# A change to a kernel

A Trainium2 kernel in raw Bass. Each change is traced through the code before it is run; then its result is given, and at the end why.

## The inputs

From the reference program:

~~~python
D_MODEL = 1024
BATCH = 1
SEQ = 512
DEPTH = 1
DEC_BATCH = 8
DEC_SEQ = 1
PAST_LEN = 2048
PAGE_SIZE = 128
MLA_HEADS = 16
Q_LORA = 384
KV_LORA = 256
NOPE_DIM = 64
ROPE_DIM = 32
V_DIM = 64
ROPE_THETA = 10000.0
Q_BLOCK = 128
SM_SCALE = 1.0 / math.sqrt(NOPE_DIM + ROPE_DIM)
SSM_EXPAND = 2
D_INNER = SSM_EXPAND * D_MODEL
SSM_HEAD_DIM = 64
SSM_HEADS = D_INNER // SSM_HEAD_DIM
SSM_GROUPS = 8
HEADS_PER_GROUP = SSM_HEADS // SSM_GROUPS
D_STATE = 128
CONV_W = 4
CONV_DIM = D_INNER + 2 * SSM_GROUPS * D_STATE
SSD_CHUNK = 128
D_FF = 4 * D_MODEL
EPS = 1e-6
IN_SPLITS = (Q_LORA, KV_LORA, ROPE_DIM, D_INNER, CONV_DIM, SSM_HEADS, D_MODEL, D_MODEL)
D_IN_PROJ = sum(IN_SPLITS)
kernel_name = "hybrid_mla_ssd_gated_decode_step"
~~~

The reference program's inputs, by name, type and shape:

~~~text
x_prompt: float32 [1, 512, 1024]
x_sample: float32 [8, 1, 1024]
cache_kv_latent: float32 [1, 160, 128, 256]
cache_k_rope: float32 [1, 160, 128, 32]
state_ssm: float32 [1, 8, 32, 64, 128]
state_conv: float32 [1, 8, 3, 4096]
page_table: int32 [8, 16]
w_in: float32 [1, 1024, 8896]
g_pre_mix: float32 [1, 1024]
g_q: float32 [1, 384]
w_uq: float32 [1, 384, 16, 96]
g_kv: float32 [1, 256]
w_uk: float32 [1, 256, 16, 64]
w_uv: float32 [1, 256, 16, 64]
w_conv: float32 [1, 4, 4096]
b_conv: float32 [1, 4096]
dt_bias: float32 [1, 32]
a_log: float32 [1, 32]
d_skip: float32 [1, 32]
g_ssm: float32 [1, 2048]
w_br_attn: float32 [1, 1024, 1024]
w_br_ssm: float32 [1, 2048, 1024]
w_out: float32 [1, 1024, 1024]
g_post_mix: float32 [1, 1024]
g_pre_mlp: float32 [1, 1024]
w_up: float32 [1, 1024, 4096]
w_down: float32 [1, 4096, 1024]
g_post_mlp: float32 [1, 1024]
~~~

## The kernel

This version passes the check below. Parts that the changes do not touch are left out, as marked.

~~~python
import numpy as np
import concourse.bass as bass
from concourse import mybir
from contextlib import ExitStack
F32 = mybir.dt.float32
F32R = mybir.dt.float32r
I32 = mybir.dt.int32
ALU = mybir.AluOpType
ACT = mybir.ActivationFunctionType
AX = mybir.AxisListType
P = 128
D_MODEL, SEQ, NB = 1024, 512, 8
T = SEQ + NB
HALF = T // 2
PAST, PAGE = 2048, 128
HEADS, Q_LORA, KV_LORA, NOPE, ROPE, V_DIM = 16, 384, 256, 64, 32, 64
# ... lines 17 to 23 left out
CHUNK = 128
NCH = SEQ // CHUNK
KT = D_MODEL // P
TOKT = 65
N_PHYS = 160
PAGES = PAST // PAGE
RAWW = 3 + SEQ + 4 * NB
CONVW = RAWW - 3
SAMP0 = SEQ + 3
IN_LIN = ["x0", "x1", "b", "c", "z0", "z1"]
HEAD_LIN = ["uq0", "uq1", "uk", "uv", "ql", "bB", "bC"]
TAIL_LIN = ["bc"] + [f"s{m}" for m in range(8)]
FIRST_LIN = IN_LIN
STEADY_LIN = HEAD_LIN + ["sA0", "x0", "sA1", "x1", "sA2", "b", "sA3", "c", "z0", "z1"] + TAIL_LIN
LAST_LIN = HEAD_LIN + ["sA0", "sA1", "sA2", "sA3"] + TAIL_LIN
FIRST_CH = IN_LIN
STEADY_CH = ["UQ", "UKV"] + IN_LIN + ["SA", "SB"]
# ... lines 41 to 47 stand in the diff
LIN_E = LIN_OV + 1
LIN_F = LIN_E + KT
LIN_N = LIN_F + KT
LIN_G = LIN_N + 2
LIN_H = LIN_G + 8 * 12
CH_C = len(PRE_CH)
CH_D = CH_C + len(FIRST_CH) + 7 * len(STEADY_CH) + len(LAST_CH)
CH_OV = CH_D + 2 * NB
CH_E = CH_OV + 2
CH_F = CH_E + KT
# ... lines 58 to 64 stand in the diff
    def next(self):
        return Place(self.index + 1, 1 - self.slot, self.turn + self.slot)
def fixed(n):
    return Place(n, n % 2, n // 2)
def looped(base, per, i, k):
    return Place(i * per + (base + k), (base + k) % 2, i * (per // 2) + (base + k) // 2)
def c_place(base, first, steady, last, i, name):
    if isinstance(i, int) and i == 0:
        return fixed(base + first.index(name))
    start = base + len(first)
    if isinstance(i, int) and i == GROUPS:
        return fixed(start + 7 * len(steady) + last.index(name))
    return looped(start, len(steady), i - 1, steady.index(name))
# ... lines 78 to 81 left out
class Chain:
    def __init__(self, eng, sem):
        self.eng, self.sem, self.base, self.local, self.i, self.per = eng, sem, 0, 0, 0, 0
    def link(self, ins):
        self.local += 1
        ins.then_inc(self.sem, 1)
        self.eng.wait_ge(self.sem, self.i * self.per + (self.base + self.local))
    def enter(self, i, per):
        self.base += self.local
        self.local, self.i, self.per = 0, i, per
    def leave(self, trips):
        assert self.local == self.per, f"links per iteration: {self.local}, stated {self.per}"
        self.base += trips * self.per
        self.local, self.i, self.per = 0, 0, 0
SMALL = {}
ARENA = 16708
SEMAPHORES = """w_loaded0 w_loaded1 w_split w_used w_hi_done dve_chain act_chain lin_done lin_free
    x_in consts_in ones_set pe_gate sp_gate act_gate exp_alog sq_x stat_done rstd_diag norm_val norm_hi act_ready
    dt_raw kpe_ready lat_sq sp_ln cs_ready rows_tr rows_ready kv_val kv_out kpe_out arena_free
    hist_in conv_out raw_act conv_acc conv_tanh xc_ready qbd_hi_s q_ready k_act v_act
# ... lines 102 to 108 stand in the diff
    at = 0
    for name, n in (("gpre", 8), ("gq", 3), ("gkv", 2), ("gssm", 16), ("gpost", 8), ("gpremlp", 8),
                    ("gpostmlp", 8), ("dskip", 16), ("dtbias", 1), ("alog", 1), ("conv", 8 * 4 * 5)):
        SMALL[name] = (at, n)
        at += n
    return at
N_SMALL = _lay_small()
def build_layer(nc, d, o):
    ctx = ExitStack()
    with ctx:
        def sb(name, shape, dt=F32):
            return ctx.enter_context(nc.sbuf_tensor(name, shape, dt))
        def sem(name):
            return ctx.enter_context(nc.semaphore(name))
# ... lines 123 to 130 left out
        o_attn = sb("o_attn", [P, KT, SEQ])
# ... lines 132 to 136 left out
        ident = sb("ident", [P, P])
# ... lines 138 to 140 left out
        ones = sb("ones", [P, P])
# ... lines 142 to 146 left out
        dtx = sb("dtx", [P, 2, NB])
        ysum = sb("ysum", [P, NB])
        qlat = sb("qlat", [P, 2, NB, HEADS])
        qpe_s = sb("qpe_s", [P, NB, HEADS])
        kpe_s = sb("kpe_s", [P, NB])
        ckv_s = sb("ckv_s", [P, 2, NB])
        qlb = sb("qlb", [P, 2, HEADS])
        qpb = sb("qpb", [P, HEADS])
        olat = sb("olat", [P, 2, NB, HEADS])
        pages = sb("pages", [1, NB * PAGES], I32)
        st = sb("st", [P, 3, 8])
        diag_flat = sb("diag", [P, T])
        diag = diag_flat[:, :].rearrange("p (c t) -> p c t", c=8)
        snb = sb("snb", [P, 3])
        sm = sb("sm", [P, 8])
        sms = sb("sms", [P, 8])
        pnd = sb("pnd", [16, 16])
        pnb = sb("pnb", [P, 16])
# ... lines 165 to 167 left out
        def part(n, pat=None, **kw):
            v = arena[:, at[0]:at[0] + n]
            at[0] += n
            assert at[0] <= ARENA, at[0]
            return v.rearrange(pat, **kw) if pat else v
        x_sb = part(KT * T, "p (k t) -> p k t", k=KT)
        sq = part(KT * T, "p (k t) -> p k t", k=KT)
        lat = part(5 * T, "p (k t) -> p k t", k=5)
        dtw = part(5 * T, "p (k t) -> p k t", k=5)
        at[0] = 0
        raw = part(4 * RAWW, "p (k t) -> p k t", k=4)
        Kt = part(2 * T, "p (h t) -> p h t", h=2)
        xc = part(4 * CONVW, "p (k t) -> p k t", k=4)
        cacc_flat = part(2 * CONVW)
        cacc = cacc_flat.rearrange("p (k t) -> p k t", k=2)
        sqg = cacc_flat[:, 0:2 * T].rearrange("p (k t) -> p k t", k=2)
        sz = part(2 * T, "p (k t) -> p k t", k=2)
        yT = part(2 * T, "p (k t) -> p k t", k=2)
        state = part(256)
        sT = arena[:, at[0]:at[0] + 1024].rearrange("p (b n) -> p b n", b=NB)
        seg = part(512, "p (h l) -> p h l", h=HPG)
        ecs = part(512, "p (h l) -> p h l", h=HPG)
        rtmp = arena[:, at[0]:at[0] + T]
        Mt = part(512, "p (h l) -> p h l", h=HPG)
        Cx = part(512, "p (h l) -> p h l", h=HPG)
        xdt = part(256)
        xdte = part(256)
        Brow = part(128)
        V = part(512, "p (c v) -> p c v", c=NCH)
        Pq = part(1024, "p (u s) -> p u s", u=2)
        PT = part(512)
# ... lines 199 to 211 stand in the diff
        mix = part(KT * T, "p (k t) -> p k t", k=KT)
        sq2 = part(KT * T, "p (k t) -> p k t", k=KT)
        relu = part(2 * T + 68)[:, 68:].rearrange("p (k t) -> p k t", k=2)
        lin = ctx.enter_context(nc.psum_tensor("lin", [P, 2, 2, 512], F32))
        Pb = ctx.enter_context(nc.psum_tensor("Pb", [P, 4, 512], F32))
        def small_of(name, k=0):
            a, _ = SMALL[name]
            return small[:, bass.ds(k + a, 1)] if not isinstance(k, int) else small[:, a + k:a + k + 1]
        def lin_cols(pl, lo=0, hi=P):
            return lin[lo:hi, pl.slot, :, 0:HALF]
        def cols(ap2d):
            return ap2d.rearrange("p (a b) -> p a b", a=2)
        def at_g(ap3, g):
            if isinstance(g, int):
                return ap3[:, g, :]
            return ap3[:, bass.ds(g, 1), :].rearrange("p a b -> p (a b)")
# ... lines 228 to 233 left out
        S = {n: sem(n) for n in SEMAPHORES}
        block = ctx.enter_context(nc.Block())
        @block.sync
        def _(sp):
            def load_chunk(n, slot):
                sp.dma_start(w_stage[:, slot, :],
                             d["wall"][bass.ds(n, 1), :, :].rearrange("a p c -> p (a c)") if not isinstance(n, int)
                             else d["wall"][n, :, :]).then_inc(S[f"w_loaded{slot}"], 16)
            def next_chunk(n, slot):
                sp.wait_ge(S["w_split"], n - 1)
                load_chunk(n, slot)
            def stream(first, last):
                pairs = (last - first) // 2
                with sp.Fori(0, pairs) as i:
                    for j in range(2):
                        next_chunk(i * 2 + (first + j), (first + j) % 2)
                if (last - first) % 2:
                    next_chunk(last - 1, (last - 1) % 2)
            for k in range(4):
                sp.dma_start(x_sb[:, 2 * k:2 * k + 2, :], d["xT"][:, 2 * k:2 * k + 2, :]).then_inc(S["x_in"], 16)
            for dst, name in ((small, "small"), (ident, "ident"), (ropet, "ropet"), (amask, "amask"),
                              (smask, "smask"), (pages, "pages")):
                sp.dma_start(dst[:, :], d[name]).then_inc(S["consts_in"], 16)
            load_chunk(0, 0)
            load_chunk(1, 1)
            stream(2, CH_D + 2)
            sp.wait_ge(S["groups_over"], 3)
# ... lines 261 to 281 stand in the diff
                sp.dma_start(x2[:, 2 * k:2 * k + 2, :], d["xT"][:, 2 * k:2 * k + 2, :]).then_inc(S["x_again"], 16)
            stream(CH_F, N_CHUNKS)
            for k in range(KT):
                sp.wait_ge(S["y_val"], k + 1)
                sp.dma_start(o["yT"][:, k, :], mix[:, k, :]).then_inc(S["y_out"], 16)
            sp.wait_ge(S["y_out"], 16 * KT)
        @block.gpsimd
        def _(pool):
            with pool.Fori(0, N_CHUNKS // 2) as i:
                for j in range(2):
                    pool.wait_ge(S["w_hi_done"], i * 2 + (j + 1))
                    pool.tensor_tensor(w_lo[:, j, :], w_stage[:, j, :], w_hi[:, j, :].bitcast(F32), ALU.subtract
                                       ).then_inc(S["w_split"], 1)
        @block.tensor
        def _(pe):
            def free_slot(pl):
                if not isinstance(pl.index, int) or pl.index >= 2:
                    pe.wait_ge(S["lin_free"], pl.index - 1)
            def open_chunk(ch, first_matmul):
                if not isinstance(ch.index, int) or ch.index >= 1:
                    first_matmul.then_inc(S["w_used"], 1)
            def linear(pl, ch, offs, rhs, opens=True):
                if opens:
                    pe.wait_ge(S["w_split"], ch.index + 1)
                free_slot(pl)
                n = len(offs)
                first = True
                for k, (off, (rh, rl)) in enumerate(zip(offs, rhs)):
                    for w, r, p in ((w_hi, rh, 0), (w_hi, rl, 1), (w_lo, rh, 2)):
                        for hf in range(2):
                            mm = pe.matmul(lin[:, pl.slot, hf, 0:HALF], w[:, ch.slot, off:off + P],
                                           r[:, hf * HALF:(hf + 1) * HALF],
                                           start=(k == 0 and p == 0), stop=(k == n - 1 and p == 2))
                            if first and opens:
                                open_chunk(ch, mm)
                            first = False
                mm.then_inc(S["lin_done"], 1)
            def act_rhs(n=KT):
                return [(act_hi[:, k, :], act_lo[:, k, :]) for k in range(n)]
            def mid_rhs(a, n):
                return [(mid_hi[:, k, :], mid_lo[:, k, :]) for k in range(a, a + n)]
            def statistics(out, src, n):
                for c in range(8):
                    for k in range(n):
                        mm = pe.matmul(out[:, c:c + 1], src[:, k, TOKT * c:TOKT * (c + 1)], ones[:, 0:1],
                                       start=(k == 0), stop=(k == n - 1))
                return mm
            def broadcast_stat(pl):
                free_slot(pl)
                for hf in range(2):
                    mm = pe.matmul(lin[:, pl.slot, hf, 0:HALF], ones[0:TOKT, :], diag[0:TOKT, 4 * hf:4 * hf + 4, :],
                                   start=True, stop=True)
                mm.then_inc(S["lin_done"], 1)
            K8 = [k * P for k in range(KT)]
# ... lines 336 to 338 left out
            statistics(Pb[0:TOKT, 2, 0:8], sq, KT).then_inc(S["stat_done"], 1)
# ... lines 340 to 345 left out
            statistics(Pb[0:TOKT, 2, 8:16], sq[:, 0:3, :], 3).then_inc(S["stat_done"], 1)
            pe.wait_ge(S["lat_sq"], 5)
            statistics(Pb[0:TOKT, 0, 0:8], sq[:, 3:5, :], 2).then_inc(S["stat_done"], 1)
# ... lines 349 to 355 left out
            for c in range(NCH):
                tr = pe.transpose(Pb[:, 3, 128 + 32 * c:160 + 32 * c], dtw[0:32, 0, CHUNK * c:CHUNK * (c + 1)],
                                  ident[0:32, 0:32])
            tr.then_inc(S["rows_tr"], 1)
            def group(i):
# ... lines 361 to 378 left out
                def transposes(u):
                    q, pb = u % 4, u % 2
                    pe.wait_ge(S["prob_ready"], g * 8 + (u + 1))
                    for j in range(q + 1):
                        tr = pe.transpose(Pb[:, 2, j * P:(j + 1) * P], Pq[:, pb, j * P:(j + 1) * P], ident[:, :])
                    tr.then_inc(S["pt_done"], 1)
                def values(u):
                    h, q, pb = u // 4, u % 4, u % 2
                    pe.wait_ge(S["pt_ready"], g * 8 + (u + 1))
                    for j in range(q + 1):
                        mm = pe.matmul(Pb[64 * h:64 * h + 64, pb, 0:P], V[:, j, 64 * h:64 * h + 64],
                                       PT[:, j * P:(j + 1) * P], start=(j == 0), stop=(j == q))
                    mm.then_inc(S["pv_done"], 1)
                def scan_front(c):
# ... lines 393 to 399 left out
                    pe.matmul(lin[:, pl.slot, 1, 3 * P:4 * P], xc[:, 2, tok], xc[:, 3, tok],
                              start=True, stop=True).then_inc(S["lin_done"], 1)
# ... lines 402 to 419 left out
                free_slot(pl)
                for c in range(NCH):
                    for k in range(2):
# ... lines 423 to 426 left out
                        for n, (x, w) in enumerate(((a, wh), (a, wl), (b, wh))):
                            mm = pe.matmul(lin[:, pl.slot, 0, c * P:(c + 1) * P], x, w,
                                           start=(k == 0 and n == 0), stop=(k == 1 and n == 2))
                mm.then_inc(S["lin_done"], 1)
                pl = c_lin(i, "ql")
                free_slot(pl)
                pe.wait_ge(S["lin_free"], c_lin(i, "uq1").index + 1)
                for k in range(2):
                    out = lin[:, pl.slot, 0, 16 * k:16 * k + 16]
                    for n, (w, r) in enumerate(((w_hi, qbd_hi), (w_hi, qbd_lo), (w_lo, qbd_hi))):
                        mm = pe.matmul(out, w[:, ch.slot, 256 + k * P:384 + k * P], r[:, :],
                                       start=(n == 0), stop=(n == 2))
                mm.then_inc(S["lin_done"], 1)
                pe.wait_ge(S["sdm_ready"], g + 1)
                pe.matmul(Pb[:, 3, 0:64], ones[0:32, :], sdm[:, :, :], start=True, stop=True
                          ).then_inc(S["sdec_mm"], 1)
                pe.wait_ge(S["xc_ready"], g * 4 + 4)
                for name, k in (("bB", 2), ("bC", 3)):
                    pl = c_lin(i, name)
                    free_slot(pl)
                    for b in range(NB):
                        mm = pe.matmul(lin[:, pl.slot, b // 4, (b % 4) * P:(b % 4 + 1) * P],
                                       xc[:, k, SAMP0 + 4 * b:SAMP0 + 4 * b + 1].to_broadcast([P, P]), ident[:, :],
                                       start=True, stop=True)
                    mm.then_inc(S["lin_done"], 1)
                pe.wait_ge(S["q_ready"], g * 2 + 2)
                pe.wait_ge(S["lin_free"], c_lin(i, "uv").index + 1)
# ... lines 454 to 466 left out
                statistics(Pb[0:TOKT, 2, 0:8], sqg, 2).then_inc(S["g_stat"], 1)
                project("z0")
                project("z1")
                pe.wait_ge(S["g_diag"], g + 1)
                broadcast_stat(c_lin(i, "bc"))
                pe.wait_ge(S["g_ready"], g * 2 + 2)
                for m in range(8):
                    linear(c_lin(i, f"s{m}"), c_chunk(i, "SA" if m < 4 else "SB"),
                           [(m % 4) * P, 512 + (m % 4) * P], mid_rhs(5, 2), opens=(m % 4 == 0))
            group(0)
            with pe.Fori(1, GROUPS) as i:
                group(i)
# ... lines 479 to 525 stand in the diff
            for pr in range(8):
                ch = fixed(CH_OV + pr // 4)
                if pr % 4 == 0:
                    pe.wait_ge(S["w_split"], ch.index + 1)
                for k in range(2):
                    off = (pr % 4) * 256 + k * P
                    view = [x[:, k * P:(k + 1) * P].rearrange("p (b h) -> p b h", b=NB)[:, :, 2 * pr:2 * pr + 2]
                            for x in (olat_hi, olat_lo)]
                    for n, (w, r) in enumerate(((w_hi, view[0]), (w_hi, view[1]), (w_lo, view[0]))):
                        mm = pe.matmul(lin[:, pl.slot, 0, 16 * pr:16 * pr + 16], w[:, ch.slot, off:off + P], r,
                                       start=(k == 0 and n == 0), stop=(k == 1 and n == 2))
                        if pr % 4 == 0 and k == 0 and n == 0:
                            open_chunk(ch, mm)
            mm.then_inc(S["lin_done"], 1)
            pe.wait_ge(S["oa_ready"], KT)
            pe.wait_ge(S["ov_ready"], 2)
            with pe.Fori(0, KT // 2) as i:
                for j in range(2):
                    linear(looped(LIN_E, 2, i, j), looped(CH_E, 2, i, j), K8, mid_rhs(0, KT))
            pe.wait_ge(S["mg_ready"], KT)
            with pe.Fori(0, KT // 2) as i:
                for j in range(2):
                    linear(looped(LIN_F, 2, i, j), looped(CH_F, 2, i, j), K8, act_rhs())
            pe.wait_ge(S["mix_sq"], KT)
            statistics(Pb[0:TOKT, 0, 0:8], sq2, KT).then_inc(S["n_stat"], 1)
# ... lines 551 to 553 left out
            statistics(Pb[0:TOKT, 0, 8:16], sq2, KT).then_inc(S["n_stat"], 1)
# ... lines 555 to 557 left out
            def up(lin_at, ch_at):
                for j in range(4):
                    linear(lin_at(j), ch_at(j), K8, act_rhs())
            def down(lin_at, ch_at, blk_slot, blk):
                pe.wait_ge(S["f_ready"], blk * 4 + 4)
                for m in range(8):
                    linear(lin_at(m), ch_at(m // 2), [k * 256 + (m % 2) * P for k in range(4)],
                           mid_rhs(4 * blk_slot, 4), opens=(m % 2 == 0))
            up(lambda j: fixed(LIN_G + j), lambda j: fixed(CH_G + j))
            with pe.Fori(0, 3) as i:
                for j in range(2):
                    la, ca = LIN_G + 4 + 12 * j, CH_G + 4 + 8 * j
                    up(lambda k: looped(la, 24, i, k), lambda k: looped(ca, 16, i, k))
                    down(lambda k: looped(la + 4, 24, i, k), lambda k: looped(ca + 4, 16, i, k), j, i * 2 + j)
# ... lines 572 to 576 left out
            statistics(Pb[0:TOKT, 0, 0:8], sq2, KT).then_inc(S["n_stat"], 1)
# ... lines 578 to 580 left out
        def _(act):
            chain = Chain(act, S["act_chain"])
            def done(pl):
                act.wait_ge(S["lin_done"], pl.index + 1)
            def round_chunk(ch):
                act.wait_ge(S[f"w_loaded{ch.slot}"], ch.turn * 16 + 16)
                if not (isinstance(ch.index, int) and ch.index < 2):
                    act.wait_ge(S["w_used"], ch.index - 1)
                act.activation(w_hi[:, ch.slot, :], w_stage[:, ch.slot, :], ACT.Copy).then_inc(S["w_hi_done"], 1)
# ... lines 590 to 620 left out
            def group(i):
# ... lines 622 to 625 left out
                if has_in:
                    if has_rest:
                        act.wait_ge(S["xc_ready"], i * 4)
                        act.wait_ge(S["conv_out"], i * 16)
                        act.dma_start(raw[:, :, SAMP0:RAWW],
                                      hist[bass.ds(i, 1)].rearrange("a p k c -> p (a k) c")).then_inc(S["hist_in"], 16)
# ... lines 632 to 648 left out
                def finish_inputs():
# ... lines 650 to 654 left out
                    act.wait_ge(S["lin_free"], c_lin(i, "c").index + 1)
# ... lines 656 to 691 left out
                for u in range(8):
# ... lines 693 to 695 left out
                    if u % 2 == 0:
# ... lines 697 to 701 left out
                        act.activation(Brow[:, :], lin[:, pl.slot, 1, 256:384], ACT.Copy).then_inc(S["a_row"], 1)
# ... lines 703 to 708 left out
                    act.activation(PT[:, 0:(q + 1) * P], Pb[:, 2, 0:(q + 1) * P], ACT.Copy).then_inc(S["pt_ready"], 1)
                    act.wait_ge(S["pv_done"], g * 8 + (u + 1))
                    act.activation(at_g(o_attn[64 * h:64 * h + 64], g)[:, q * P:(q + 1) * P],
                                   Pb[64 * h:64 * h + 64, pb, 0:P], ACT.Copy).then_inc(S["o_ready"], 1)
                    if u == 1:
                        for t in range(2):
                            act.wait_ge(S["st_new"], g * 2 + (t + 1))
                            act.dma_start(o["stateT"][:, bass.ds(g * 4 + 2 * t, 2), :, :].rearrange(
                                "b h p n -> (h p) b n"), sS[:, t]).then_inc(S[f"st_out{t}"], 16)
                act.wait_ge(S["state_ready"], g * 4 + 4)
                act.dma_start(o["ssmT"][bass.ds(g, 1)].rearrange("a p c -> p (a c)"), state[:, :]
# ... lines 720 to 727 left out
                round_chunk(c_chunk(i, "SB"))
                if has_in:
                    finish_inputs()
                else:
                    round_chunk(c_chunk(i, "SB").next())
            group(0)
            with act.Fori(1, GROUPS) as i:
# ... lines 735 to 737 left out
            def load_rows(b):
                for j in range(PAGES):
                    page = act.value_load(pages[0:1, bass.ds(b * PAGES + j, 1)], min_val=0, max_val=N_PHYS - 1)
                    act.dma_start(kr[:, j, :], d["cache"][bass.ds(page, 1), :, 256:512].rearrange("a p c -> p (a c)")
                                  ).then_inc(S["pg_r"], 16)
            for k in range(KT):
                act.wait_ge(S["lin_done"], LIN_D)
                act.activation(mid_hi[:, k, 0:SEQ], o_attn[:, k, :], ACT.Copy).then_inc(S["oa_hi"], 1)
# ... lines 746 to 750 left out
            round_chunk(fixed(CH_D + 1))
            per = len(ROW_LIN)
            def row(b, last):
                def pl_of(name):
                    return looped(LIN_D, per, b, ROW_LIN.index(name))
                act.wait_ge(S["s_bias"], b + 1)
                act.activation(Pexp[0:16, 0:PAST], Pb[0:16, :, :].rearrange("p a b -> p (a b)"), ACT.Exp,
                               bias=sms[0:16, 2:3], scale=SM_SCALE, accum_out=sms[0:16, 3:4])
                act.activation(Pexp[0:16, PAST:PAST + 1], Pexp[0:16, PAST:PAST + 1], ACT.Exp,
                               bias=sms[0:16, 2:3], scale=SM_SCALE).then_inc(S["s_exp"], 1)
                done(pl_of("ga"))
                act.activation(cols(at_g(sga, b)), lin_cols(pl_of("ga")), ACT.Tanh, scale=0.5
                               ).then_inc(S["ga_tanh"], 1)
                done(pl_of("gb"))
# ... lines 765 to 774 stand in the diff
            act.wait_ge(S["lin_free"], LIN_OV)
            act.activation(olat_hi[:, :], olat[:, :, :, :].rearrange("p k b h -> p (k b h)"), ACT.Copy
                           ).then_inc(S["olat_hi_s"], 1)
            round_chunk(fixed(CH_OV + 1))
            round_chunk(fixed(CH_E))
            done(fixed(LIN_OV))
            for h in range(2):
                src = lin[64 * h:64 * h + 64, LIN_OV % 2, 0, 0:128].rearrange("p (k b h) -> p k b h", k=8, h=2)
                act.activation(mid_hi[64 * h:64 * h + 64, :, SEQ:T], src[:, :, :, h], ACT.Copy).then_inc(S["ov_hi"], 1)
            with act.Fori(0, KT // 2) as i:
                for j in range(2):
                    round_chunk(looped(CH_E, 2, i, j + 1))
                    act.wait_ge(S["mg_val"], i * 2 + (j + 1))
                    act.activation(at_g(act_hi, i * 2 + j), etmp[:, j, :], ACT.Copy).then_inc(S["mg_hi"], 1)
            with act.Fori(0, KT // 2) as i:
                for j in range(2):
                    pl = looped(LIN_F, 2, i, j)
                    round_chunk(looped(CH_F, 2, i, j + 1))
                    done(pl)
# ... lines 794 to 800 left out
            def up(lin_at, ch_at, blk_slot):
                for j in range(4):
                    pl = lin_at(j)
                    round_chunk(ch_at(j + 1))
                    done(pl)
                    act.activation(cols(relu[:, j % 2, :]), lin_cols(pl), ACT.Relu).then_inc(S["relu_a"], 1)
                    act.wait_ge(S["lin_free"], pl.index + 1)
                    act.activation(mid_hi[:, 4 * blk_slot + j, :], relu[:, j % 2, :], ACT.Copy
                                   ).then_inc(S["f_hi"], 1)
            def down(ch_at, n=4):
                for j in range(n):
                    round_chunk(ch_at(j + 1))
            up(lambda j: fixed(LIN_G + j), lambda j: fixed(CH_G + j), 0)
            with act.Fori(0, 3) as i:
                for j in range(2):
                    la, ca = LIN_G + 4 + 12 * j, CH_G + 4 + 8 * j
                    up(lambda k: looped(la, 24, i, k), lambda k: looped(ca, 16, i, k), 1 - j)
                    down(lambda k: looped(ca + 4, 16, i, k))
# ... lines 819 to 822 left out
            act.wait_ge(S["lin_free"], LIN_H)
# ... lines 824 to 826 left out
        def _(dve):
            chain = Chain(dve, S["dve_chain"])
            link = chain.link
            def done(pl):
                dve.wait_ge(S["lin_done"], pl.index + 1)
# ... lines 832 to 842 left out
            def normed(n, src, gain, pl, val, hi_of, lo_of, s_val, s_hi, s_ready, base):
# ... lines 844 to 853 left out
                dve.nop().then_inc(S["lin_free"], 1)
            dve.memset(ones[:, :], 1.0).then_inc(S["ones_set"], 1)
# ... lines 856 to 875 left out
            dve.tensor_copy(kpe_s[64:96, :], Kt[64:96, 0, SEQ:T]).then_inc(S["lin_free"], 1)
            for k in range(5):
                done(fixed(2 + k))
                dve.wait_ge(S["lat_sq"], k + 1)
                dve.tensor_copy(cols(lat[:, k, :]), lin_cols(fixed(2 + k))).then_inc(S["lin_free"], 1)
# ... lines 881 to 915 left out
            def group(i):
# ... lines 917 to 919 left out
                def raw_samples(k):
                    if has_in:
# ... lines 922 to 926 left out
                        dve.tensor_copy(raw[:, k, SAMP0 + 3:RAWW:4], lin[:, pl.slot, 1, HALF - NB:HALF]
                                        ).then_inc(S["lin_free"], 1)
                def z_gate():
                    for k in range(2):
                        dve.wait_ge(S["z_tanh"], i * 2 + (k + 1))
                        pl = c_lin(i, f"z{k}")
                        dve.scalar_tensor_tensor(cols(sz[:, k, :]), cols(sz[:, k, :]), 1.0, lin_cols(pl),
                                                 ALU.add, ALU.mult).then_inc(S["lin_free"], 1)
                def conv(k):
                    def tap(n):
                        return small_of("conv", i * 20 + (5 * k + n))
                    if k == 0:
                        dve.wait_ge(S["lin_free"], c_lin(i, "c").index + 1)
# ... lines 940 to 977 left out
                def scan_front(c):
# ... lines 979 to 994 left out
                    dve.tensor_tensor(Mt[:, :, :], repeat(lin[:, pl.slot, 1, 384:512], HPG), seg[:, :, :], ALU.mult
                                      ).then_inc(S["lin_free"], 1)
# ... lines 997 to 1000 left out
                def scan_back(c):
# ... lines 1002 to 1006 left out
                    if c == 0:
                        dve.tensor_copy(state[:, :], Pb[:, 3, 256:512]).then_inc(S["state_ready"], 1)
# ... lines 1009 to 1019 left out
                for h in range(2):
# ... lines 1021 to 1026 left out
                    dve.tensor_tensor(qbd_lo[64 * h:64 * h + 64, 8 * h:8 * h + 8],
                                      lin[0:64, pl.slot, 1, HALF - NB:HALF],
                                      qbd_hi[64 * h:64 * h + 64, 8 * h:8 * h + 8].bitcast(F32), ALU.subtract
                                      ).then_inc(S["lin_free"], 1)
# ... lines 1031 to 1035 left out
                dve.tensor_copy(cols(Kt[0:64, 1, :]), lin_cols(pl, 64, 128)).then_inc(S["lin_free"], 1)
# ... lines 1037 to 1039 left out
                dve.tensor_copy(V[:, 2:4, :], lin[:, pl.slot, 0, 256:512].rearrange("p (c v) -> p c v", c=2)
                                ).then_inc(S["lin_free"], 1)
# ... lines 1042 to 1046 left out
                cp.then_inc(S["lin_free"], 1)
# ... lines 1048 to 1057 left out
                for t in range(2):
# ... lines 1059 to 1061 left out
                    dve.tensor_tensor(sS[:, t], sS[:, t], sT[:, :, :], ALU.add).then_inc(S["st_new"], 1)
                    dve.wait_ge(S["st_new"], g * 2 + (t + 1))
                dve.nop().then_inc(S["lin_free"], 1)
                pl = c_lin(i, "bC")
                bC = lin[:, pl.slot, :, :].rearrange("p a (b n) -> p (a b) n", b=4)
                done(pl)
                for t in range(2):
                    link(dve.tensor_tensor(sT[:, :, :], bC, sS[:, t], ALU.mult))
                    link(dve.reduce_sum(ysum[:, :], sT[:, :, :], AX.X))
                    dve.scalar_tensor_tensor(yT[:, t, SEQ:T], xc[:, t, SAMP0:CONVW:4], small_of("dskip", g * 2 + t),
                                             ysum[:, :], ALU.mult, ALU.add)
                dve.nop().then_inc(S["lin_free"], 1)
# ... lines 1074 to 1084 left out
                if has_in:
                    dve.wait_ge(S["g_stat"], g + 1)
                    inverse_rms(Pb[0:TOKT, 2, 0:8], 0.25 / (D_INNER // GROUPS), S["g_diag"])
                    z_gate()
                else:
                    dve.wait_ge(S["g_stat"], g + 1)
                    inverse_rms(Pb[0:TOKT, 2, 0:8], 0.25 / (D_INNER // GROUPS), S["g_diag"])
                pl = c_lin(i, "bc")
                done(pl)
# ... lines 1094 to 1100 left out
                dve.nop().then_inc(S["lin_free"], 1)
                dve.wait_ge(S["state_out"], g * 16 + 16)
                for m in range(8):
                    pl = c_lin(i, f"s{m}")
                    done(pl)
                    dve.tensor_tensor(cols(acc[:, m, :]), cols(acc[:, m, :]), lin_cols(pl), ALU.add
                                      ).then_inc(S["lin_free"], 1)
# ... lines 1108 to 1111 left out
                if has_in:
                    silu(3)
            group(0)
            with dve.Fori(1, GROUPS) as i:
                chain.enter(i - 1, GROUP_LINKS)
                group(i)
            chain.leave(GROUPS - 1)
            group(GROUPS)
            dve.drain().then_inc(S["groups_over"], 1)
            for k in range(KT):
                dve.wait_ge(S["oa_hi"], k + 1)
                dve.tensor_tensor(mid_lo[:, k, 0:SEQ], o_attn[:, k, :], mid_hi[:, k, 0:SEQ].bitcast(F32), ALU.subtract
# ... lines 1124 to 1138 stand in the diff
                done(pl)
                link(dve.tensor_tensor(sms[0:16, 1:2], lin[0:16, pl.slot, 0, 0:1], sms[0:16, 0:1], ALU.max))
                dve.tensor_copy(Pexp[0:16, PAST:PAST + 1], lin[0:16, pl.slot, 0, 0:1]).then_inc(S["lin_free"], 1)
                dve.tensor_scalar(sms[0:16, 2:3], sms[0:16, 1:2], -SM_SCALE, None, ALU.mult).then_inc(S["s_bias"], 1)
# ... lines 1143 to 1153 stand in the diff
                dve.scalar_tensor_tensor(at_g(acc, b), tg[:, :], 1.0, at_g(acc, b), ALU.add, ALU.mult
                                         ).then_inc(S["lin_free"], 1)
                pl = pl_of("PT")
# ... lines 1157 to 1173 stand in the diff
            for h in range(2):
                dve.wait_ge(S["ov_hi"], h + 1)
                src = lin[64 * h:64 * h + 64, LIN_OV % 2, 0, 0:128].rearrange("p (k b h) -> p k b h", k=8, h=2)
                dve.tensor_tensor(mid_lo[64 * h:64 * h + 64, :, SEQ:T], src[:, :, :, h],
                                  mid_hi[64 * h:64 * h + 64, :, SEQ:T].bitcast(F32), ALU.subtract
                                  ).then_inc(S["ov_ready"], 1)
            dve.wait_ge(S["ov_ready"], 2)
            dve.nop().then_inc(S["lin_free"], 1)
            with dve.Fori(0, KT // 2) as i:
                for j in range(2):
                    pl = looped(LIN_E, 2, i, j)
                    m = i * 2 + j
                    done(pl)
                    dve.scalar_tensor_tensor(cols(etmp[:, j, :]), cols(at_g(sga, m)), 1.0, lin_cols(pl),
                                             ALU.add, ALU.mult).then_inc(S["lin_free"], 1)
                    dve.wait_ge(S["lin_free"], pl.index + 1)
                    dve.tensor_tensor(etmp[:, j, :], etmp[:, j, :], at_g(acc, m), ALU.add).then_inc(S["mg_val"], 1)
# ... lines 1191 to 1194 left out
            with dve.Fori(0, KT // 2) as i:
                for j in range(2):
                    pl = looped(LIN_F, 2, i, j)
                    dve.wait_ge(S["mix_sq"], i * 2 + (j + 1))
                    dve.tensor_copy(cols(at_g(mix, i * 2 + j)), lin_cols(pl)).then_inc(S["lin_free"], 1)
            dve.wait_ge(S["n_stat"], 1)
            inverse_rms(Pb[0:TOKT, 0, 0:8], 0.25 / D_MODEL, S["n_diag"])
            dve.wait_ge(S["x_again"], 16 * 4)
            pl = fixed(LIN_N)
            done(pl)
            for k in range(KT):
                link(dve.scalar_tensor_tensor(cols(mix[:, k, :]), cols(mix[:, k, :]), small_of("gpost", k),
                                              lin_cols(pl), ALU.mult, ALU.mult))
                dve.tensor_tensor(x2[:, k, :], x2[:, k, :], mix[:, k, :], ALU.add).then_inc(S["x2_val"], 1)
            dve.nop().then_inc(S["lin_free"], 1)
            dve.wait_ge(S["n_stat"], 2)
            inverse_rms(Pb[0:TOKT, 0, 8:16], 1.0 / D_MODEL, S["n_diag"])
            normed(KT, lambda k: x2[:, k, :], lambda k: small_of("gpremlp", k), fixed(LIN_N + 1), lambda k: mix[:, k, :],
                   lambda k: act_hi[:, k, :], lambda k: act_lo[:, k, :], S["h_val"], S["h_hi"], S["h_ready"], 0)
            def up(lin_at, blk_slot, blk):
                for j in range(4):
                    pl = lin_at(j)
                    dve.wait_ge(S["relu_a"], blk * 4 + (j + 1))
                    dve.tensor_tensor(cols(relu[:, j % 2, :]), lin_cols(pl), cols(relu[:, j % 2, :]), ALU.mult
                                      ).then_inc(S["lin_free"], 1)
# ... lines 1220 to 1223 left out
            def down(lin_at):
                for m in range(8):
                    pl = lin_at(m)
                    done(pl)
                    dve.tensor_tensor(cols(acc[:, m, :]), cols(acc[:, m, :]), lin_cols(pl), ALU.add
                                      ).then_inc(S["lin_free"], 1)
            up(lambda j: fixed(LIN_G + j), 0, 0)
            with dve.Fori(0, 3) as i:
# ... lines 1232 to 1243 left out
            for k in range(KT):
                link(dve.scalar_tensor_tensor(cols(mix[:, k, :]), cols(acc[:, k, :]), small_of("gpostmlp", k),
                                              lin_cols(pl), ALU.mult, ALU.mult))
                dve.tensor_tensor(mix[:, k, :], mix[:, k, :], x2[:, k, :], ALU.add).then_inc(S["y_val"], 1)
# ... lines 1248 to 1391 left out
~~~

## The check

Each version is built for the chip and then run in the instruction-level simulator with its race detector on. The run must end, and the outputs must be finite and agree with the reference within bounds. A version can fail by a data race, a semaphore race, a deadlock, NaN or inf, wrong values, a read of memory that it has not written, or a refusal by the build. The simulator fills memory that was never written with NaN and refuses most reads of bytes that still belong to an earlier tile.

## Change 1, to the kernel above

~~~diff
--- before.py
+++ after.py
@@ -41,7 +41,7 @@
 LAST_CH = ["UQ", "UKV", "SA", "SB"]
 PRE_LIN = ["bcx", "misc", "q0", "q1", "q2", "kv0", "kv1", "bcq", "bckv"]
 PRE_CH = ["misc", "q0", "q1", "q2", "kv0", "kv1"]
-ROW_LIN = ["SN", "ga", "gb", "PT", "PN", "OL"]
+ROW_LIN = ["SN", "ga", "gb", "PT", "OL", "OT"]
 LIN_C = len(PRE_LIN)
 LIN_D = LIN_C + len(FIRST_LIN) + 7 * len(STEADY_LIN) + len(LAST_LIN)
 LIN_OV = LIN_D + NB * len(ROW_LIN)
@@ -58,7 +58,7 @@
 CH_G = CH_F + KT
 N_CHUNKS = CH_G + 8 * 8
 GROUP_LINKS = 67
-ROW_LINKS = 4
+ROW_LINKS = 10
 class Place:
     def __init__(self, index, slot, turn):
         self.index, self.slot, self.turn = index, slot, turn
@@ -102,7 +102,7 @@
     sdm_ready sdec_mm st_in0 st_in1 st_new st_out0 st_out1 scores max_bias exp_done prob_ready
     pt_done pt_ready pv_done o_ready csm_ready a_row a_seg a_exp b_ready y_done state_ready state_out
     yg_ready sqg_ready g_stat g_diag g_val g_hi g_ready z_tanh groups_over
-    oa_hi oa_ready pg_k pg_r qb_ready sc_done s_bias s_exp s_prob pn_ready ga_tanh gb_tanh
+    oa_hi oa_ready pg_k pg_r qb_ready sc_done s_bias s_exp  pn_ready ga_tanh gb_tanh
     olat_hi_s olat_ready ov_hi ov_ready mg_val mg_hi mg_ready
     mix_sq x_again n_stat n_diag x2_val x2_sq h_val h_hi h_ready relu_a f_hi f_ready acc_sq y_val y_out""".split()
 def _lay_small():
@@ -199,13 +199,15 @@
         sS = part(2048, "p (t b n) -> p t b n", t=2, b=NB)
         Qt = part(2 * T, "p (h t) -> p h t", h=2)
         at[0] = 0
-        kT = part(PAGES * 256, "p (j c) -> p j c", j=PAGES)
+        kT0 = part(PAGES * 256, "p (j c) -> p j c", j=PAGES)
+        kT1 = o_attn[:, :, :].rearrange("p k t -> p (k t)").rearrange("p (j c) -> p j c", j=PAGES)
         kr = part(PAGES * 256, "p (j c) -> p j c", j=PAGES)
         ropek = part(PAGES * PAGE, "p (j t) -> p j t", j=PAGES)
         Pexp = part(PAST + 4)
         PTs = part(256, "p (j h) -> p j h", j=PAGES)
         sga = part(KT * T, "p (k t) -> p k t", k=KT)
         tg = diag_flat
+        ol_sb = diag_flat[0:16, 0:256]
         at[0] = 0
         x2 = part(KT * T, "p (k t) -> p k t", k=KT)
         etmp = arena[:, at[0]:at[0] + 2 * T].rearrange("p (k t) -> p k t", k=2)
@@ -261,21 +263,28 @@
             for n in ("st_out0", "st_out1", "state_out", "conv_out"):
                 sp.wait_ge(S[n], 16 * GROUPS)
             sp.wait_ge(S["kpe_out"], 16)
-            def load_keys(b):
+            def load_keys(b, odd):
+                lo = 64 + 32 * odd
                 for j in range(PAGES):
                     page = sp.value_load(pages[0:1, bass.ds(b * PAGES + j, 1)], min_val=0, max_val=N_PHYS - 1)
-                    sp.dma_start(kT[:, j, :], d["cache"][bass.ds(page, 1), :, 0:256].rearrange("a p c -> p (a c)")
+                    sp.dma_start((kT0, kT1)[odd][:, j, :],
+                                 d["cache"][bass.ds(page, 1), :, 0:256].rearrange("a p c -> p (a c)")
                                  ).then_inc(S["pg_k"], 16)
-                    sp.dma_start(ropek[64:96, j, :],
+                    sp.dma_start(ropek[lo:lo + 32, j, :],
                                  d["rope"][bass.ds(page, 1), :, :].rearrange("a p c -> p (a c)")
                                  ).then_inc(S["pg_k"], 16)
-            load_keys(0)
-            with sp.Fori(1, NB) as b:
-                sp.wait_ge(S["sc_done"], b)
-                sp.sem_inc(S["sp_gate"], 1)
-                load_keys(b)
-                for j in range(2):
-                    next_chunk(b * 2 + (CH_D + j), (CH_D + j) % 2)
+            load_keys(0, 0)
+            sp.wait_ge(S["oa_ready"], KT)
+            load_keys(1, 1)
+            for j in range(2):
+                next_chunk(CH_D + 2 + j, (CH_D + j) % 2)
+            with sp.Fori(1, NB // 2) as i:
+                for odd in range(2):
+                    sp.wait_ge(S["sc_done"], i * 2 + (odd - 1))
+                    sp.sem_inc(S["sp_gate"], 1)
+                    load_keys(i * 2 + odd, odd)
+                    for j in range(2):
+                        next_chunk(i * 4 + (CH_D + 2 * odd + j), (CH_D + j) % 2)
             stream(CH_OV, CH_F)
             sp.wait_ge(S["lin_free"], LIN_OV)
             for k in range(4):
@@ -479,47 +488,57 @@
             group(GROUPS)
             pe.drain().then_inc(S["groups_over"], 1)
             per = len(ROW_LIN)
-            with pe.Fori(0, NB) as b:
+            def row(i, odd):
+                b = i * 2 + odd
+                lo = 64 + 32 * odd
                 def pl_of(name):
-                    return looped(LIN_D, per, b, ROW_LIN.index(name))
+                    return looped(LIN_D, 2 * per, i, odd * per + ROW_LIN.index(name))
                 pe.wait_ge(S["qb_ready"], b + 1)
                 pl = pl_of("SN")
                 free_slot(pl)
                 for k in range(2):
                     pe.matmul(lin[0:16, pl.slot, 0, 0:1], qlb[:, k, :], snb[:, k:k + 1], start=(k == 0), stop=False)
-                pe.matmul(lin[0:16, pl.slot, 0, 0:1], qpb[64:96, :], snb[64:96, 2:3], start=False, stop=True
+                pe.matmul(lin[0:16, pl.slot, 0, 0:1], qpb[lo:lo + 32, :], snb[lo:lo + 32, 2:3], start=False, stop=True
                           ).then_inc(S["lin_done"], 1)
                 pe.wait_ge(S["pg_k"], b * (32 * PAGES) + 32 * PAGES)
                 for n in range(4):
                     for k in range(2):
-                        pe.matmul(Pb[0:16, n, :], qlb[:, k, :], kT[:, 4 * n:4 * n + 4, k * P:(k + 1) * P],
+                        pe.matmul(Pb[0:16, n, :], qlb[:, k, :], (kT0, kT1)[odd][:, 4 * n:4 * n + 4, k * P:(k + 1) * P],
                                   start=(k == 0), stop=False)
-                    mm = pe.matmul(Pb[0:16, n, :], qpb[64:96, :], ropek[64:96, 4 * n:4 * n + 4, :],
+                    mm = pe.matmul(Pb[0:16, n, :], qpb[lo:lo + 32, :], ropek[lo:lo + 32, 4 * n:4 * n + 4, :],
                                    start=False, stop=True)
                 mm.then_inc(S["sc_done"], 1)
                 for j, name in enumerate(("ga", "gb")):
-                    linear(pl_of(name), looped(CH_D, 2, b, j), K8, act_rhs())
+                    linear(pl_of(name), looped(CH_D, 4, i, 2 * odd + j), K8, act_rhs())
                 pl = pl_of("PT")
                 free_slot(pl)
-                pe.wait_ge(S["s_prob"], b + 1)
+                pe.wait_ge(S["s_exp"], b + 1)
                 pe.sem_inc(S["pe_gate"], 1)
                 for j in range(PAGES):
                     tr = pe.transpose(lin[:, pl.slot, 0, 16 * j:16 * j + 16], Pexp[0:16, j * P:(j + 1) * P],
                                       ident[0:16, 0:16])
                 tr.then_inc(S["lin_done"], 1)
-                pl = pl_of("PN")
+                pl = pl_of("OL")
+                free_slot(pl)
+                pe.wait_ge(S["lin_free"], pl_of("PT").index + 1)
+                pe.wait_ge(S["pg_r"], b * (16 * PAGES) + 16 * PAGES)
+                for j in range(PAGES):
+                    mm = pe.matmul(lin[0:16, pl.slot, 0, 0:256], PTs[:, j, :], kr[:, j, :],
+                                   start=(j == 0), stop=(j == PAGES - 1))
+                mm.then_inc(S["lin_done"], 1)
+                pl = pl_of("OT")
                 free_slot(pl)
                 pe.wait_ge(S["pn_ready"], b + 1)
-                pe.matmul(lin[:, pl.slot, 0, 0:16], ones[0:16, :], pnd[:, :], start=True, stop=True
-                          ).then_inc(S["lin_done"], 1)
-                pl = pl_of("OL")
-                pe.wait_ge(S["lin_free"], pl_of("PT").index + 1)
-                pe.wait_ge(S["pg_r"], b * (16 * PAGES) + 16 * PAGES)
+                pe.matmul(lin[:, pl.slot, 1, 0:16], ones[0:16, :], pnd[:, :], start=True, stop=True)
+                pe.wait_ge(S["lin_free"], pl_of("OL").index + 1)
+                pe.sem_inc(S["pe_gate"], 1)
                 for k in range(2):
-                    for j in range(PAGES):
-                        mm = pe.matmul(lin[:, pl.slot, k, 0:16], kr[:, j, k * P:(k + 1) * P], PTs[:, j, :],
-                                       start=(j == 0), stop=(j == PAGES - 1))
-                mm.then_inc(S["lin_done"], 1)
+                    tr = pe.transpose(lin[:, pl.slot, 0, 16 * k:16 * k + 16], ol_sb[:, k * P:(k + 1) * P],
+                                      ident[0:16, 0:16])
+                tr.then_inc(S["lin_done"], 1)
+            with pe.Fori(0, NB // 2) as i:
+                for odd in range(2):
+                    row(i, odd)
             pl = fixed(LIN_OV)
             free_slot(pl)
             pe.wait_ge(S["olat_ready"], 1)
@@ -765,10 +784,10 @@
                 act.activation(cols(tg[:, :]), lin_cols(pl_of("gb")), ACT.Tanh, scale=0.5).then_inc(S["gb_tanh"], 1)
                 round_chunk(looped(CH_D, 2, b, 2))
                 if not last:
-                    round_chunk(looped(CH_D, 2, b, 3))
                     act.wait_ge(S["lin_done"], b * per + (LIN_D + per))
                     act.sem_inc(S["act_gate"], 1)
                     load_rows(b + 1)
+                    round_chunk(looped(CH_D, 2, b, 3))
             with act.Fori(0, NB - 1) as b:
                 row(b, False)
             row(NB - 1, True)
@@ -1124,15 +1143,16 @@
                                   ).then_inc(S["oa_ready"], 1)
             dve.wait_ge(S["groups_over"], 3)
             per = len(ROW_LIN)
-            with dve.Fori(0, NB) as b:
-                chain.enter(b, ROW_LINKS)
+            def row(i, odd):
+                b = i * 2 + odd
+                lo = 64 + 32 * odd
+                one = bass.ds(b, 1)
                 def pl_of(name):
-                    return looped(LIN_D, per, b, ROW_LIN.index(name))
-                one = bass.ds(b, 1)
+                    return looped(LIN_D, 2 * per, i, odd * per + ROW_LIN.index(name))
                 dve.tensor_copy(qlb[:, :, :], qlat[:, :, one, :].rearrange("p k o h -> p k (o h)"))
-                dve.tensor_copy(qpb[64:96, :], qpe_s[64:96, one, :].rearrange("p o h -> p (o h)"))
+                dve.tensor_copy(qpb[lo:lo + 32, :], qpe_s[64:96, one, :].rearrange("p o h -> p (o h)"))
                 dve.tensor_copy(snb[:, 0:2], ckv_s[:, :, one].rearrange("p k o -> p (k o)"))
-                dve.tensor_copy(snb[64:96, 2:3], kpe_s[64:96, one]).then_inc(S["qb_ready"], 1)
+                dve.tensor_copy(snb[lo:lo + 32, 2:3], kpe_s[64:96, one]).then_inc(S["qb_ready"], 1)
                 dve.wait_ge(S["sc_done"], b + 1)
                 link(dve.reduce_max(sms[0:16, 0:1], Pb[0:16, :, :].rearrange("p a b -> p (a b)"), AX.X))
                 pl = pl_of("SN")
@@ -1143,11 +1163,8 @@
                 dve.wait_ge(S["s_exp"], b + 1)
                 link(dve.tensor_tensor(sms[0:16, 4:5], sms[0:16, 3:4], Pexp[0:16, PAST:PAST + 1], ALU.add))
                 link(dve.reciprocal(sms[0:16, 5:6], sms[0:16, 4:5]))
-                dve.tensor_scalar(Pexp[0:16, 0:PAST + 1], Pexp[0:16, 0:PAST + 1], sms[0:16, 5:6], None, ALU.mult
-                                  ).then_inc(S["s_prob"], 1)
-                dve.wait_ge(S["s_prob"], b + 1)
-                dve.tensor_scalar(pnd[:, :], ident[0:16, 0:16], Pexp[0:16, PAST:PAST + 1], None, ALU.mult
-                                  ).then_inc(S["pn_ready"], 1)
+                dve.tensor_scalar(pnd[:, :], ident[0:16, 0:16], Pexp[0:16, PAST:PAST + 1], sms[0:16, 5:6],
+                                  ALU.mult, ALU.mult).then_inc(S["pn_ready"], 1)
                 dve.wait_ge(S["ga_tanh"], b + 1)
                 dve.nop().then_inc(S["lin_free"], 1)
                 dve.wait_ge(S["gb_tanh"], b + 1)
@@ -1157,17 +1174,24 @@
                 done(pl)
                 dve.tensor_copy(PTs[:, :, :], lin[:, pl.slot, 0, 0:256].rearrange("p (j h) -> p j h", j=PAGES)
                                 ).then_inc(S["lin_free"], 1)
-                pl = pl_of("PN")
-                done(pl)
-                dve.tensor_copy(pnb[:, :], lin[:, pl.slot, 0, 0:16]).then_inc(S["lin_free"], 1)
-                dve.wait_ge(S["lin_free"], pl.index + 1)
                 pl = pl_of("OL")
                 done(pl)
+                dve.wait_ge(S["lin_free"], pl_of("gb").index + 1)
+                dve.tensor_scalar(ol_sb, lin[0:16, pl.slot, 0, 0:256], sms[0:16, 5:6], None, ALU.mult
+                                  ).then_inc(S["lin_free"], 1)
+                pl = pl_of("OT")
+                done(pl)
+                link(dve.tensor_copy(pnb[:, :], lin[:, pl.slot, 1, 0:16]))
                 for k in range(2):
                     ol = dve.scalar_tensor_tensor(olat[:, k, one, :].rearrange("p o h -> p (o h)"), pnb[:, :],
-                                                  ckv_s[:, k, one], lin[:, pl.slot, k, 0:16], ALU.mult, ALU.add)
+                                                  ckv_s[:, k, one], lin[:, pl.slot, 0, 16 * k:16 * k + 16],
+                                                  ALU.mult, ALU.add)
                 ol.then_inc(S["lin_free"], 1)
-            chain.leave(NB)
+            with dve.Fori(0, NB // 2) as i:
+                chain.enter(i, ROW_LINKS)
+                for odd in range(2):
+                    row(i, odd)
+            chain.leave(NB // 2)
             dve.wait_ge(S["olat_hi_s"], 1)
             dve.tensor_tensor(olat_lo[:, :], olat[:, :, :, :].rearrange("p k b h -> p (k b h)"),
                               olat_hi[:, :].bitcast(F32), ALU.subtract).then_inc(S["olat_ready"], 1)
~~~

### Trace

1. The diff, hunk by hunk:
   - `ROW_LIN` swaps "PN","OL" for "OL","OT".
   - `ROW_LINKS` goes from 4 to 10.
   - Semaphore `s_prob` is dropped.
   - `kT` becomes `kT0` (arena) and `kT1` (over `o_attn`), and `ol_sb` is laid on `diag_flat`.
   - SP `load_keys(b, odd)` writes `kT0`/`kT1` and `ropek[lo:lo+32]`. It prefetches row 1 and counts on `pg_k`. The chunk indices are rewritten.
   - The PE row is unrolled by two: PT waits on `s_exp`, OL becomes [16,256], and OT transposes it back.
   - ACT rounds chunk 3 after `load_rows`.
   - DVE places `qpb`/`snb` by parity, drops the normalisation of Pexp, scales OL, and links `pnb`.
   - The DVE loop is entered with pairs of rows.

2. Places. `LIN_D` = 9+6+7*26+20 = 217. ROW_LIN still has six names, so `LIN_OV` = 265. Row 0 has SN 217 (slot 1), ga slot 0, gb slot 1, PT slot 0, OL slot 1 and OT slot 0. `looped(LIN_D, 12, i, odd*6+k)` gives row 1's SN 223. Row 7 (i=3, odd=1) ends at 36+217+11 = 264. ACT still uses `looped(LIN_D, 6, b, ...)`, and 12i+6odd equals 6b. The slots agree because 6 is even.

3. Chunks. `CH_D` = 6+6+70+4 = 86. The first two new loads are 88 and 89, in slots 0 and 1. With i=1, odd=0 the loads are 90 and 91. With i=3, odd=1 they are 12+86+2+{0,1} = 100 and 101. `stream(CH_OV, ...)` starts at 102, so none is missed or doubled.

4. Links. A row has reduce_max, the max, the add, the reciprocal and the `pnb` copy, five in all and ten per pair. The assert in `leave` holds, and the wait value `i*10 + base + local` follows the real increments.

5. Space. `kT0` 4096 + `kr` 4096 + `ropek` 2048 + Pexp 2052 + PTs 256 + `sga` 4160 = 16708 fp32 elements, exactly `ARENA`. `kT1` needs 16*256 = 4096, and `o_attn` holds 8*512 = 4096.

6. Can `load_keys(1, 1)` overwrite `o_attn` while it is read? SP runs `sp.wait_ge(S["oa_ready"], KT)`. Each `oa_ready` increment sits on the DVE subtract that reads `o_attn[:, k]`, which itself waited on `oa_hi`, ACT's read. Eight increments cover both readers.

7. Can refills overwrite keys in use? Row 2 (i=1, odd=0) waits `sc_done` >= 1, so row 0's scores are finished with `kT0` and `ropek[64:96]`. Row 3 waits for 2, row 7 for 6. The bytes are guarded.

8. Does `pg_k` still tell one row's landing from the next's? Each row issues 32 DMAs of 16, so 512 counts. PE waits `b * (32 * PAGES) + 32 * PAGES`, which is 512 for row 0. The old code issued row 1 only after `sc_done` >= 1, and that increment follows PE's wait for 512, so at most one row was in flight. The new code issues row 0, waits only for `oa_ready`, then issues row 1. `oa_ready` comes from DVE subtracts behind `oa_hi`. In the printed lines neither depends on `pg_k`, and SP never waits on `pg_k`.

9. With numbers: row 0 may have landed 31 DMAs fully and part of the last, a count of, say, 500. Twelve engine completions from row 1 then bring the count to 512. PE proceeds while bytes of `kT0` or `ropek[64:96]` are still to land. The Trainium skill's DMA page says that completion is not FIFO per issuing engine, and that two DMAs in flight sharing one semaphore can satisfy an earlier wait. Both rows going through SP therefore gives no order.

10. The middle trip has the same shape. Row 2 is issued after `sc_done` >= 1 while row 1's 512 may be outstanding. PE's row 1 wait for 1024 can be met by a mix of rows 1 and 2. On i=3, odd=1, row 7 is released by `sc_done` >= 6, so row 6's wait for 3584 stands open to row 7's increments. The buffers were split by parity, but the semaphore was not; `w_loaded0`/`w_loaded1` by contrast have one per slot.

11. Remaining places, PE side. PT reads Pexp after `s_exp`, which is on ACT's second exp, behind the first in a strict FIFO. OL computes [16,256] from PTs [128,16] and `kr` [128,256], 1 KiB in one bank, and waits PT's free and `pg_r`. OT puts the `pnd` product in bank 1 of slot 0 and the two transposes in bank 0, after OL's free. The final `lin_done` follows all three in PE order.

12. `ol_sb` overlies `tg`. DVE waits `lin_free` >= gb.index+1 before writing, and the next `tg` write by ACT follows `lin_done` for the whole row. That also covers OT's read of `ol_sb`.

13. Arithmetic. Pexp stays unnormalised, OL is scaled by `sms[5]`, and `pnd` is scaled by the same reciprocal. The sum matches the old form.

14. Operands at partition 96: `qpb[96:128]` and `ropek[96:128]` are both written at 96, and the Trainium skill's TensorE page allows starts of 0, 32, 64 and 96. Whether the builder narrows that is not shown.

15. Deadlock: ACT's delayed chunk 89 needs row 0's OT, which needs no later chunk. SP's chunk 91 waits `w_split` >= 90, reached afterwards. No cycle appears.

16. Weighing: the only fault found is `pg_k` shared by two rows in flight, from the first row pair onward. It stands whatever the timing, since nothing orders row 1's increments after row 0's wait. A missed wait would also expose a data race on the keys, but the ambiguous wait is the root and should be reported first. The forecast is a semaphore race on `pg_k`.

Verdict before the run: it fails with a semaphore race (chance of passing: 9 in 100).

### Result

The version failed with a semaphore race.

~~~text
SemaphoreRace: PE (I-3598) waits for semaphore $177 pg_k >= 512, which can be met by SP (I-110) (incremented it to 16), SP (I-115) (incremented it to 32), SP (I-129) (incremented it to 48), SP (I-134) (incremented it to 64), SP (I-148) (incremented it to 80), SP (I-153) (incremented it to 96), SP (I-167) (incremented it to 112), SP (I-172) (incremented it to 128), SP (I-186) (incremented it to 144), SP (I-191) (incremented it to 160), SP (I-205) (incremented it to 176), SP (I-210) (incremented it to 192), SP (I-224) (incremented it to 208), SP (I-229) (incremented it to 224), SP (I-243) (incremented it to 240), SP (I-248) (incremented it to 256), SP (I-262) (incremented it to 272), SP (I-267) (incremented it to 288), SP (I-281) (incremented it to 304), SP (I-286) (incremented it to 320), SP (I-300) (incremented it to 336), SP (I-305) (incremented it to 352), SP (I-319) (incremented it to
~~~

## Trying a fix

Steps 8 to 10 found this fault. PE (I-3598) is row 0's wait for `pg_k` >= 512, and the SP instructions named before the message is cut are `load_keys` increments. `load_keys(1, 1)` opened the overlap. Each parity needs its own semaphore, counted in `i`; `sc_done` already orders its reuse.

~~~diff
--- before.py
+++ after.py
@@ -103,5 +103,5 @@
     pt_done pt_ready pv_done o_ready csm_ready a_row a_seg a_exp b_ready y_done state_ready state_out
     yg_ready sqg_ready g_stat g_diag g_val g_hi g_ready z_tanh groups_over
-    oa_hi oa_ready pg_k pg_r qb_ready sc_done s_bias s_exp  pn_ready ga_tanh gb_tanh
+    oa_hi oa_ready pg_k0 pg_k1 pg_r qb_ready sc_done s_bias s_exp pn_ready ga_tanh gb_tanh
     olat_hi_s olat_ready ov_hi ov_ready mg_val mg_hi mg_ready
     mix_sq x_again n_stat n_diag x2_val x2_sq h_val h_hi h_ready relu_a f_hi f_ready acc_sq y_val y_out""".split()
@@ -270,8 +270,8 @@
                     sp.dma_start((kT0, kT1)[odd][:, j, :],
                                  d["cache"][bass.ds(page, 1), :, 0:256].rearrange("a p c -> p (a c)")
-                                 ).then_inc(S["pg_k"], 16)
+                                 ).then_inc(S[f"pg_k{odd}"], 16)
                     sp.dma_start(ropek[lo:lo + 32, j, :],
                                  d["rope"][bass.ds(page, 1), :, :].rearrange("a p c -> p (a c)")
-                                 ).then_inc(S["pg_k"], 16)
+                                 ).then_inc(S[f"pg_k{odd}"], 16)
             load_keys(0, 0)
             sp.wait_ge(S["oa_ready"], KT)
@@ -501,5 +501,5 @@
                 pe.matmul(lin[0:16, pl.slot, 0, 0:1], qpb[lo:lo + 32, :], snb[lo:lo + 32, 2:3], start=False, stop=True
                           ).then_inc(S["lin_done"], 1)
-                pe.wait_ge(S["pg_k"], b * (32 * PAGES) + 32 * PAGES)
+                pe.wait_ge(S[f"pg_k{odd}"], i * (32 * PAGES) + 32 * PAGES)
                 for n in range(4):
                     for k in range(2):
~~~

Rows 0, 2, 4 and 6 count 512 each on `pg_k0`, the odd rows on `pg_k1`. Row 2's loads wait for `sc_done` >= 1, which follows row 0's wait; row 3's wait for 2, and later trips repeat this. The dropped `s_prob` makes up for the extra semaphore. The remaining risk is a hidden second fault in the new OL and OT steps, the `ol_sb` overlay or left-out lines. The recounted places, chunks and waits show none, so passing is likely. Chance of passing: 85 in 100.

The patched version passed the check.

The patched version passes, so with one semaphore per parity the race is gone; it was not run on a chip. The patch cures the fault. It keeps row 1's early `load_keys(1, 1)` and the parity buffers, and adds no wait. `pg_r` needs no such split: `load_rows(b + 1)` waits for the whole of row b. The three hunks were run only together.

## Why change 1 failed

The rule: an increment that a wait for DMA increments did not count must be ordered after that wait, or after the increments it counted. Before the change, `sp.wait_ge(S["sc_done"], b)` stood before every later `load_keys(b)` and gave that order.

A chip could be harmed: the Trainium skill's DMA page reports stale data on trn2 when two DMAs in flight shared one semaphore.

The trace in hindsight. The forecast was right. Step 8 decided it, by comparing what releases row 1's loads before and after the change; steps 9 and 10 hold in their arithmetic. The patched version keeps the partition-96 operands that step 14 left open, so the build and simulator accept them; a chip is not settled. It also keeps the ACT order and wait of step 15, and its run reached the end, which bears out the finding of no cycle. Step 8 rests on the printed lines of SP, PE, ACT and DVE only.

To carry over. When a prefetch is deepened by splitting a buffer into two, check that every load whose increments a wait does not count uses another semaphore, or is ordered after that wait or after the increments that the wait counted. A split semaphore needs the same check each time one half is used again.
